# A change to a kernel

A Trainium2 kernel in raw Bass. Each change is traced through the code before it is run; then its result is given, and at the end why.

## The inputs

From the reference program:

~~~python
D_MODEL = 1024
BATCH = 1
SEQ = 512
DEPTH = 1
CHUNK = 64
DN_HEADS = 8
DN_HEAD_DIM = 128
DN_WIDTH = DN_HEADS * DN_HEAD_DIM
CONV_WIDTH = 4
AT_HEADS = 8
AT_HEAD_DIM = 64
AT_WIDTH = AT_HEADS * AT_HEAD_DIM
LEFT_CHUNKS = 8
BAND = LEFT_CHUNKS + 1
REL_CLIP = 256
N_EXPERTS = 64
TOP_K = 6
EXPERT_DIM = 256
SHARED_DIM = 256
ROUTED_SCALE = 2.5
MOE_BLOCK = 128
ALPHA = (2 * DEPTH) ** 0.25
BETA_INIT = (8 * DEPTH) ** -0.25
LN_EPS = 1e-5
RMS_EPS = 1e-6
L2_EPS = 1e-6
NEG_INF = -1e30
_IN_SPLITS = (DN_WIDTH, DN_WIDTH, DN_WIDTH, DN_WIDTH, DN_HEADS, DN_HEADS,
              AT_WIDTH, AT_WIDTH, AT_WIDTH, D_MODEL, D_MODEL)
IN_COLS = sum(_IN_SPLITS)
SPLIT_POINTS = tuple(int(v) for v in np.cumsum(_IN_SPLITS)[:-1])
kernel_name = "hybrid_deltanet_chunkattn_moe_deepnorm"
_drawn_inputs = setup_inputs
def setup_inputs(seed: int = 0) -> dict:
    key = jax.random.key(seed)
    ks = jax.random.split(key, 24)
    L, D = DEPTH, D_MODEL
    nrm = jax.random.normal
    dt = jnp.exp(jax.random.uniform(ks[4], (L, DN_HEADS)) * (math.log(0.1) - math.log(0.001))
                 + math.log(0.001))
    return {
        'x': nrm(ks[0], (BATCH, SEQ, D), jnp.float32),
        'w_in': nrm(ks[1], (L, D, IN_COLS), jnp.float32) * D ** -0.5,
        'conv_w': nrm(ks[2], (L, CONV_WIDTH, 3 * DN_WIDTH), jnp.float32) * CONV_WIDTH ** -0.5,
        'a_log': jnp.log(jax.random.uniform(ks[3], (L, DN_HEADS), jnp.float32, 1.0, 16.0)),
        'dt_bias': dt + jnp.log(-jnp.expm1(-dt)),
        'dn_norm_w': 1.0 + 0.02 * nrm(ks[5], (L, DN_HEAD_DIM), jnp.float32),
        'rel_table': 0.5 * nrm(ks[6], (L, AT_HEADS, 2 * REL_CLIP + 1), jnp.float32),
        'w_branch_a': nrm(ks[7], (L, DN_WIDTH, D), jnp.float32) * DN_WIDTH ** -0.5,
        'w_branch_b': nrm(ks[8], (L, AT_WIDTH, D), jnp.float32) * AT_WIDTH ** -0.5,
        'w_out': nrm(ks[9], (L, D, D), jnp.float32) * D ** -0.5 * BETA_INIT,
        'ln1_g': 1.0 + 0.02 * nrm(ks[10], (L, D), jnp.float32),
        'ln1_b': 0.02 * nrm(ks[11], (L, D), jnp.float32),
        'router_w': nrm(ks[12], (L, D, N_EXPERTS), jnp.float32) * D ** -0.5,
        'router_bias': 0.01 * nrm(ks[13], (L, N_EXPERTS), jnp.float32),
        'expert_w_gate_up': nrm(ks[14], (L, N_EXPERTS, D, 2 * EXPERT_DIM), jnp.float32) * D ** -0.5,
        'expert_w_down': nrm(ks[15], (L, N_EXPERTS, EXPERT_DIM, D), jnp.float32)
                         * EXPERT_DIM ** -0.5 * BETA_INIT,
        'shared_w_gate_up': nrm(ks[16], (L, D, 2 * SHARED_DIM), jnp.float32) * D ** -0.5,
        'shared_w_down': nrm(ks[17], (L, SHARED_DIM, D), jnp.float32) * SHARED_DIM ** -0.5 * BETA_INIT,
        'ln2_g': 1.0 + 0.02 * nrm(ks[18], (L, D), jnp.float32),
        'ln2_b': 0.02 * nrm(ks[19], (L, D), jnp.float32),
    }
def setup_inputs(seed=0):
    import zlib
    import numpy as np
    out = dict(_drawn_inputs(seed))
    spreads = {}
    factors = {'dn_norm_w': 2.776, 'ln2_g': 2.908, 'ln2_b': 2.842}
    for name, (base, spread) in spreads.items():
        noise = np.random.default_rng([zlib.crc32(name.encode()), seed]).standard_normal(out[name].shape)
        drawn = base * np.exp(spread * noise) if base else spread * noise
        out[name] = __import__('jax').numpy.asarray(drawn.astype(out[name].dtype))
    for name, factor in factors.items():
        out[name] = (out[name] * factor).astype(out[name].dtype)
    return out
~~~

## The kernel

This version passes the check below. Parts that the changes do not touch are left out, as marked.

~~~python
import itertools
from contextlib import ExitStack
import concourse.bass as bass
from concourse import mybir
F32 = mybir.dt.float32
F32R = mybir.dt.float32r
BF16 = mybir.dt.bfloat16
I32 = mybir.dt.int32
ALU = mybir.AluOpType
ACT = mybir.ActivationFunctionType
AX = mybir.AxisListType
P = 128
D = 1024
SEQ = 512
KC = D // P
TT = SEQ // P
HEADS = 8
# ... lines 18 to 22 left out
AW = AHEADS * AD
# ... lines 24 to 49 left out
AQ0 = BA0 + 2 * HEADS
AK0 = AQ0 + AW
AV0 = AK0 + AW
# ... lines 53 to 62 left out
    def sems(self, name, n):
        return [self.sem(f"{name}{i}") for i in range(n)]
def run_phase(nc, phase, *args):
    with ExitStack() as ctx:
        mem = Memory(nc, ctx)
# ... lines 68 to 70 left out
def setup_phase(nc, mem, T, ps, x, w_in, conv_w, a_log, dt_bias, dn_norm_w):
# ... lines 72 to 89 left out
    xs, xT, GT = T["x"], T["xT"], T["GT"]
# ... lines 91 to 95 left out
    w_head, w_ready, proj_done = T["w_head"], T["w_ready"], T["proj_done"]
    with nc.Block() as block:
        @block.sync
        def _(sp):
            for t in range(TT):
                sp.dma_start(xs[:, t, :], x[0, t * P:(t + 1) * P, :]).then_inc(x_in, 16)
            sp.dma_start(w_ba[:, :, :],
                         w_in[:, BA0:AQ0].rearrange("(c p) n -> p c n", p=P)).then_inc(ba_in, 16)
            for g, at in enumerate((Q0, K0, V0, Z0)):
                sp.dma_start(w_head[:, g, :, :], w_in[:, at:at + P].rearrange("(c p) n -> p c n", p=P)) \
                    .then_inc(w_ready[g], 16)
        @block.gpsimd
        def _(pool):
# ... lines 109 to 112 left out
            for i, value in enumerate((L2_EPS, RMS_EPS, LN_EPS)):
# ... lines 114 to 116 left out
            nc.gpsimd.affine_select(out=ident[:, :], in_=ident[:, :], compare_op=ALU.not_equal, fill=1.0,
                                    base=0, pattern=[[-1, P]], channel_multiplier=1).then_inc(const_ready, 1)
            nc.gpsimd.affine_select(out=upper[:, :], in_=ones[:, :], compare_op=ALU.is_ge, fill=0.0,
                                    base=0, pattern=[[1, P]], channel_multiplier=-1).then_inc(const_ready, 1)
            for l in range(LEVELS):
# ... lines 122 to 126 left out
                nc.gpsimd.affine_select(out=half, in_=half, compare_op=ALU.is_ge, fill=0.0, base=0,
# ... lines 128 to 130 left out
                nc.gpsimd.affine_select(out=half, in_=half, compare_op=ALU.is_ge, fill=0.0, base=b - 1,
# ... lines 132 to 135 left out
        def _(pe):
# ... lines 137 to 148 left out
            for t in range(TT):
                for c in range(KC):
                    mm = nc.tensor.matmul(ps[4][:, t * 16:t * 16 + 16], xT[:, c, t * P:(t + 1) * P], w_ba[:, c, :],
                                          start=(c == 0), stop=(c == KC - 1))
            mm.then_inc(ba_psum, 1)
            def projection(g):
                pe.wait_ge(w_ready[g], 16)
                for c in range(KC):
                    mm = nc.tensor.matmul(ps[g][:, :], w_head[:, g, c, :], xT[:, c, :], start=(c == 0), stop=(c == KC - 1))
                mm.then_inc(proj_done[g], 1)
# ... lines 159 to 165 left out
            nc.tensor.transpose(ps[7][0:HEADS * TT, 0:P], gw[:, 0, :], ident[:, :]).then_inc(gc_psum, 1)
        @block.scalar
        def _(act):
            act.dma_start(cw_rows[:, :], conv_w.rearrange("i (g c) -> (i g) c", c=P)).then_inc(small_in, 16)
            act.dma_start(bias_row[:, 0:HEADS], dt_bias[0:1, :].partition_broadcast(P)).then_inc(small_in, 16)
            act.dma_start(bias_row[:, HEADS:2 * HEADS], a_log[0:1, :].partition_broadcast(P)).then_inc(small_in, 16)
            act.dma_start(T["dn_w"][:, :], dn_norm_w.rearrange("a p -> p a")).then_inc(small_in, 16)
            for c in range(0, KC, 2):
                act.wait_ge(xT_psum, c + 1)
                nc.scalar.copy(xT[:, c, :], ps[c % 4][:, :]).then_inc(xT_copied, 1)
                act.wait_ge(xT_copied, c + 2)
            b_in = T["ba"][:, :].rearrange("p (t n) -> p n t", n=16)[:, 0:HEADS, :]
# ... lines 178 to 181 left out
            nc.scalar.activation(bias_row[:, 2 * HEADS:3 * HEADS], bias_row[:, HEADS:2 * HEADS],
# ... lines 183 to 193 left out
        def _(dve):
            for c in range(1, KC, 2):
                dve.wait_ge(xT_psum, c + 1)
                dve.wait_ge(xT_copied, c)
                nc.vector.tensor_copy(xT[:, c, :], ps[c % 4][:, :]).then_inc(xT_copied, 1)
# ... lines 199 to 204 left out
            a_in = T["ba"][:, :].rearrange("p (t n) -> p n t", n=16)[:, HEADS:2 * HEADS, :]
            v = lambda k: gw[:, k, :].rearrange("p (h t) -> p h t", t=TT)
            row = lambda k: bias_row[:, k * HEADS:(k + 1) * HEADS].unsqueeze(2).broadcast_to([P, HEADS, TT])
# ... lines 208 to 233 left out
            nc.vector.tensor_copy(T["gcT"][:, :], ps[7][0:HEADS * TT, 0:P]).then_inc(gc_ready, 1)
def delta_phase(nc, mem, T, ps, w_in, rel_table, rel_scratch, gc_rows, sums):
    S = mem.sem
    w_ready, proj_done = T["w_ready"], T["proj_done"]
# ... lines 238 to 280 left out
    xT, GT, cw, dnT, eps = T["xT"], T["GT"], T["cw"], T["dnT"], T["eps"]
    w_head = T["w_head"]
# ... lines 283 to 298 left out
    vb = mem.sb("vb", [P, TT, P])
    qdT = mem.sb("qdT", [P, TT, P])
    LTd = mem.sb("LT_diagonal", [P, TT, HB])
    LTo = mem.sb("LT_corner", [HB, TT, HB])
    QK = mem.sb("QK", [P, TT, P])
    LO = mem.sb("LO", [P, LEVELS - 1, TT, HB])
    X = mem.sb("X", [P, TT, HB])
    XT = mem.sb("XT", [P, TT, HB])
    Y = mem.sb("Y", [P, TT, HB])
    XF = mem.sb("XT_whole", [P, TT, P])
    unit = mem.sb("unit_blocks", [P, HB])
    level = mem.sb("level_blocks", [P, LEVELS - 1, HB])
    wTn = mem.sb("wTn", [P, TT, P])
    vn = mem.sb("vn", [P, TT, P])
    St = mem.sb("state", [P, 2, P])
    on = mem.sb("on", [P, TT, P])
    sq = mem.sb("sq_scratch", [P, 3, TT, P])
    osq = mem.sb("osq", [P, 4, TT])
    EXT = SEQ + P
    w_av = mem.sb("w_av", [P, KC, AW])
    w_pair = T["aoT"][:, :, :].rearrange("p j (b n) -> p (j b) n", n=P)
    tab = mem.sb("rel_tab", [AHEADS, 2 * CLIP + 1])
    ext = mem.sb("rel_ext", [AHEADS, EXT])
    bias, av, qkT = T["bias"], T["av"], T["qkT"]
    zero, zero_ready, zeroed = mem.sb("zero_rows", [P, D // 2]), S("zero_ready"), S("zeroed")
    tiles = lambda bank: bank[:, :].rearrange("p (n i) -> p n i", n=TT)
    halves = [slice(0, HB), slice(HB, P)]
    packed = lambda bank, part=slice(0, P): bank[part, 0:TT * HB].rearrange("p (n i) -> p n i", n=TT)
    per_tile = lambda col: col.unsqueeze(2).broadcast_to([P, TT, P])
    all_tiles = lambda m: m.unsqueeze(1).broadcast_to([P, TT, P])
    all_packed = lambda m: m.unsqueeze(1).broadcast_to([P, TT, HB])
    cols = [Q0, K0, V0, Z0]
    rows = gc_rows.rearrange("(h t) p -> h (t p)", t=TT)
    with nc.Block() as block:
        @block.sync
        def _(sp):
            def load(g, m):
                sp.dma_start(w_head[:, g, :, :], w_in[:, bass.ds(cols[g] + m * P, P)].rearrange(
                    "(c p) n -> p c n", p=P)).then_inc(w_ready[g], 16)
            def load_decays(m):
                sp.dma_start(gcr[:, :], rows[bass.ds(m, 1), :].partition_broadcast(P)).then_inc(gcr_in, 16)
            sp.dma_start(gc_rows[:, :], T["gcT"][:, :]).then_inc(gc_out, 16)
            sp.dma_start(tab[:, :], rel_table).then_inc(rel_in, 16)
            sp.wait_ge(gc_out, 16)
            load_decays(0)
            for g in range(4):
                sp.wait_ge(proj_done[g], 1)
                load(g, 1)
            sp.wait_ge(d_ready, 1)
            sp.wait_ge(egr_ready, 1)
            load_decays(1)
            sp.wait_ge(rel_built, 2)
            sp.dma_start(rel_scratch[:, :], ext[:, :]).then_inc(rel_out, 16)
            sp.wait_ge(rel_out, 16)
            for h in range(AHEADS):
                window = bass.AP(tensor=rel_scratch.tensor, offset=h * EXT, ap=[[1, P], [1, SEQ]])
                sp.dma_start(bias[:, h, :], window).then_inc(bias_in, 16)
            sp.dma_start(w_av[:, :, :], w_in[:, AV0:GA0].rearrange("(c p) n -> p c n", p=P)).then_inc(av_in, 16)
            for g, at in enumerate((AQ0, AK0)):
                sp.dma_start(w_pair[:, g * KC:(g + 1) * KC, :], w_in[:, at:at + P].rearrange(
                    "(c p) n -> p c n", p=P)).then_inc(aq_in[g], 16)
            with sp.Fori(2, HEADS) as m:
                for g in range(4):
                    sp.wait_ge(proj_done[g], m)
                    load(g, m)
                    if g == 1:
                        sp.wait_ge(d_ready, m)
                        sp.wait_ge(egr_ready, m)
                        load_decays(m)
            sp.wait_ge(zero_ready, 1)
            for a in sums:
# ... lines 370 to 375 stand in the diff
            def projection(g, c, head1, bank):
                if c == 0:
                    pe.wait_ge(w_ready[g], 16 * head1)
                mm = nc.tensor.matmul(bank[:, :], w_head[:, g, c, :], xT[:, c, :],
                                      start=(c == 0), stop=(c == KC - 1))
                if c == KC - 1:
                    mm.then_inc(proj_done[g], 1)
            for g in range(2, 4):
                for c in range(KC):
                    projection(g, c, 1, ps[g])
            def attention_product(g, c):
                if c == 0:
                    if g == 0:
                        pe.wait_ge(tap_done[2][3], HEADS)
                        pe.wait_ge(av_in, 16)
                    elif g == 1:
                        pe.wait_ge(silu_done[3], HEADS)
                    else:
                        pe.wait_ge(av_ready[g - 2], 1)
                    if g >= TT:
                        pe.wait_ge(aq_in[g - TT], 16)
                if g < TT:
                    mm = nc.tensor.matmul(ps[g % 2][:, :], xT[:, c, g * P:(g + 1) * P], w_av[:, c, :],
                                          start=(c == 0), stop=(c == KC - 1))
                else:
                    mm = nc.tensor.matmul(ps[g % 2][:, :], w_pair[:, (g - TT) * KC + c, :], xT[:, c, :],
                                          start=(c == 0), stop=(c == KC - 1))
                if c == KC - 1:
                    mm.then_inc(av_psum[g] if g < TT else aq_psum[g - TT], 1)
            def block_products(bank, left, right):
                for n in range(TT):
                    for part in halves:
                        mm = nc.tensor.matmul(bank[part, n * HB:(n + 1) * HB], left(part, n), right(part, n),
                                              start=True, stop=True)
                return mm
            def body(h, fillers):
                now = h + 1
                groups = 4 if fillers else TT + 2
                queue = [(g, c) for g in range(groups) for c in range(KC)]
                def fill(n):
                    for _ in range(min(n, len(queue))):
                        g, c = queue.pop(0)
                        if not fillers:
                            attention_product(g, c)
                            continue
                        if c == 0:
                            if g == 0:
                                pe.wait_ge(tap_done[2][3], now)
                            elif g == 1:
                                pe.wait_ge(silu_done[3], now)
                            elif g == 2:
                                pe.wait_ge(tap_done[0][3], now + 1)
                            else:
                                pe.wait_ge(tap_done[1][3], now + 1)
                        projection(g, c, now + 1, ps[g % 2])
                pe.wait_ge(silu_done[1], now)
                for n in range(TT):
                    mm = nc.tensor.transpose(ps[3][:, n * P:(n + 1) * P], ch[:, 1, n * P:(n + 1) * P], ident[:, :])
                mm.then_inc(tok_psum[1], 1)
                for n in range(TT):
                    at = slice(n * P, (n + 1) * P)
                    mm = nc.tensor.matmul(ps[5][:, at], ch[:, 1, at], ch[:, 1, at], start=True, stop=True)
                mm.then_inc(kk_psum, 1)
                pe.wait_ge(silu_done[0], now)
                for n in range(TT):
                    at = slice(n * P, (n + 1) * P)
                    mm = nc.tensor.matmul(ps[7][:, at], ch[:, 1, at], ch[:, 0, at], start=True, stop=True)
                mm.then_inc(kq_psum, 1)
                for g, bank in ((0, 2), (2, 4)):
                    pe.wait_ge(silu_done[g], now)
                    for n in range(TT):
                        mm = nc.tensor.transpose(ps[bank][:, n * P:(n + 1) * P], ch[:, g, n * P:(n + 1) * P], ident[:, :])
                    mm.then_inc(tok_psum[g], 1)
                fill(8)
# ... lines 450 to 452 left out
                fill(1)
                for l in range(1, LEVELS - 1):
# ... lines 455 to 460 left out
                    fill(1)
# ... lines 462 to 469 left out
                    fill(1)
# ... lines 471 to 476 left out
                fill(1)
# ... lines 478 to 483 left out
                fill(1)
# ... lines 485 to 489 left out
                for n in range(TT):
# ... lines 491 to 498 left out
                    fill(1)
# ... lines 500 to 509 left out
                    fill(1)
                fill(3)
# ... lines 512 to 515 left out
                fill(len(queue))
            pe.wait_ge(tap_done[2][3], 1)
            pe.wait_ge(silu_done[3], 1)
            with pe.Fori(0, HEADS - 1) as h:
                body(h, True)
            body(HEADS - 1, False)
        @block.gpsimd
        def _(pool):
# ... lines 524 to 541 left out
            with pool.Fori(0, HEADS - 1) as h:
                body(h, False)
            body(HEADS - 1, True)
# ... lines 545 to 547 left out
        def _(act):
            def silus(h, head1, first):
# ... lines 550 to 552 left out
                act.wait_ge(proj_done[3], head1)
# ... lines 554 to 616 left out
            with act.Fori(0, HEADS - 1) as h:
                body(h, False)
            body(HEADS - 1, True)
# ... lines 620 to 625 left out
        def _(dve):
            def tap(g, k, head1, first=False):
                if k == 0:
                    dve.wait_ge(proj_done[g], head1)
# ... lines 630 to 638 left out
            def take_taps(h, head1):
                nc.vector.tensor_copy(cwh[:, :], cw[:, :].rearrange("p (k h) -> p k h", h=HEADS)[:, :, h]).then_inc(cwh_ready, 1)
# ... lines 641 to 696 left out
                dve.wait_ge(egr_ready, now)
                nc.vector.tensor_tensor(qdT[:, :, :].rearrange("p n i -> p (n i)"), ch[:, 0, :], egr[:, :],
                                        ALU.mult).then_inc(q_scaled, 1)
                dve.wait_ge(qsq_ready, now)
                nc.vector.tensor_scalar(qterm[:, :], ssq[:, 0:TT], RMS_EPS * P * P, RMS_EPS * P * P * L2_EPS,
                                        ALU.mult, ALU.add).then_inc(qterm_ready, 1)
                for l in range(1, LEVELS - 1):
                    dve.wait_ge(z_psum[l], now)
                    dve.wait_ge(x_ready[l - 1], now)
                    nc.vector.tensor_tensor(X[:, :, :], X[:, :, :], packed(ps[2]), ALU.subtract).then_inc(x_ready[l], 1)
                    dve.wait_ge(zt_psum[l], now)
                    dve.wait_ge(xt_ready[l - 1], now)
                    if l < LEVELS - 2:
                        nc.vector.tensor_tensor(XT[:, :, :], XT[:, :, :], packed(ps[3]), ALU.subtract).then_inc(xt_ready[l], 1)
                    else:
                        nc.vector.tensor_tensor(XF[halves[0], :, 0:HB], XT[halves[0], :, :], packed(ps[3], halves[0]),
                                                ALU.subtract)
                        nc.vector.tensor_tensor(XF[halves[1], :, HB:P], XT[halves[1], :, :], packed(ps[3], halves[1]),
                                                ALU.subtract).then_inc(xt_ready[l], 1)
                    if not last and l in (1, 2):
                        if l == 1:
                            dve.wait_ge(q_scaled, now)
                        tap(0, 2 * l - 2, now + 1)
                        tap(0, 2 * l - 1, now + 1)
                        if l == 2:
                            decays(h + 1, now + 1)
                    if not last and l in (4, 5):
                        tap(1, 2 * l - 8, now + 1)
                        tap(1, 2 * l - 7, now + 1)
                for n in range(TT):
                    if n < TT - 1:
                        dve.wait_ge(s_psum[n], now)
                        if n == 0:
                            nc.vector.tensor_copy(St[:, 0, :], ps[6][:, 0:P]).then_inc(s_ready[0], 1)
                        else:
                            dve.wait_ge(s_ready[n - 1], now)
                            nc.vector.scalar_tensor_tensor(out=St[:, n % 2, :], in0=St[:, (n - 1) % 2, :],
                                                           scalar=hc[:, 4, n:n + 1], in1=ps[6][:, 0:P],
                                                           op0=ALU.mult, op1=ALU.add).then_inc(s_ready[n], 1)
                    if not last and n in (2, 3):
                        tap(2, 2 * n - 4, now + 1)
                        tap(2, 2 * n - 3, now + 1)
                dve.wait_ge(osq_ready, now)
                dve.wait_ge(qterm_ready, now)
                nc.vector.tensor_tensor(osq[:, 1, :], osq[:, 0, :], qterm[:, :], ALU.add).then_inc(osum_ready, 1)
                dve.wait_ge(ro_ready, now)
                nc.vector.tensor_tensor(on[:, :, :], tiles(ps[7]), per_tile(osq[:, 3, :]), ALU.mult).then_inc(o_ready, 1)
                dve.wait_ge(ot_psum, now)
                dve.wait_ge(silu_done[3], now)
                nc.vector.scalar_tensor_tensor(out=dnT[:, h, :], in0=ps[6][:, :], scalar=T["dn_w"][:, 0:1], in1=zs[:, :],
                                               op0=ALU.mult, op1=ALU.mult).then_inc(dn_done, 1)
            with dve.Fori(0, HEADS - 1) as h:
                body(h, False)
            body(HEADS - 1, True)
def attention_phase(nc, mem, T, ps, w_in):
    S = mem.sem
    pair_in = mem.sems("pair_in", 2)
    pair_psum = mem.sems("pair_psum", 2)
    qk_ready = mem.sems("qk_ready", 2)
    hi_ready = S("hi_ready")
    sc_psum = mem.sems("sc_psum", 2)
    sc_ready = mem.sems("sc_ready", 2)
    nm_ready = mem.sems("nm_ready", 2)
    ex_ready = mem.sems("ex_ready", 2)
    rs_ready = mem.sems("rs_ready", 2)
    pr_ready = mem.sems("pr_ready", 2)
    pt_psum = mem.sems("pt_psum", 2)
    pt_ready = mem.sems("pt_ready", 2)
    pv_psum = S("pv_psum")
    ao_ready = S("ao_ready")
# ... lines 767 to 772 stand in the diff
    PACKED = 10 * P
    sc = mem.sb("scores", [P, 2, 2, PACKED])
    small = mem.sb("softmax_small", [P, 2, 3, 2 * TT])
    PT = mem.sb("weightsT", [P, 2, 2, SEQ])
    cols = [AQ0, AK0]
    ORDER = (3, 2, 1, 0)
    turn_of = lambda n: TT - 1 - n
    def rows_of(j, e, n):
        return sc[:, j % 2, e, START[n]:START[n] + (n + 1) * P]
# ... lines 782 to 790 stand in the diff
        @block.gpsimd
# ... lines 792 to 799 stand in the diff
                for full, high, low in both:
                    nc.gpsimd.tensor_tensor(low[:, at, :].bitcast(F32R), full[:, at, :], high[:, at, :], ALU.subtract)
        @block.tensor
# ... lines 803 to 812 stand in the diff
                for e in range(2):
                    at = slice(AD * e, AD * e + AD)
                    done = TT * j + turn_of(n)
                    if n == ORDER[0] and e == 0 and j:
                        for g in range(2):
                            pe.wait_ge(qk_ready[g], j)
                    if done:
                        pe.wait_ge(sc_ready[e], done)
                    nc.tensor.matmul(ps[2 + e][:, 0:(n + 1) * P], qk[j % 2][at, 0, n * P:(n + 1) * P],
                                     qk[j % 2][at, 1, 0:(n + 1) * P], start=True, stop=True).then_inc(sc_psum[e], 1)
            def transposes(j, kt):
                for e in range(2):
                    done = TT * j + kt
                    pe.wait_ge(pr_ready[e], TT * j + TT)
                    if done:
                        pe.wait_ge(pt_ready[e], done)
                    for n in range(kt, TT):
                        mm = nc.tensor.transpose(ps[4 + e][:, n * P:(n + 1) * P], rows_of(j, e, n)[:, kt * P:(kt + 1) * P],
                                                 ident[:, :])
                    mm.then_inc(pt_psum[e], 1)
            def values(j, kt):
                for e in range(2):
                    at = slice(AD * e, AD * e + AD)
                    pe.wait_ge(pt_ready[e], TT * j + kt + 1)
                    if kt == 0 and j >= 2:
                        pe.wait_ge(ao_ready, j - 1)
                    mm = nc.tensor.matmul(ps[6 + j % 2][at, kt * P:SEQ], av[:, kt, j * P + AD * e:j * P + AD * e + AD],
                                          PT[:, kt % 2, e, kt * P:SEQ], start=(kt == 0), stop=(kt == TT - 1))
                mm.then_inc(pv_psum, 1)
            def fill(queue, n):
                for _ in range(min(n, len(queue))):
                    projection(*queue.pop(0))
# ... lines 845 to 851 stand in the diff
                transposes(j, 0)
                if ahead:
                    scores(j + 1, 3)
                fill(queue, 4)
                values(j, 0)
                if ahead:
                    scores(j + 1, 2)
                transposes(j, 1)
                fill(queue, 4)
                values(j, 1)
                if ahead:
                    scores(j + 1, 1)
                transposes(j, 2)
                fill(queue, 4)
                if ahead:
                    scores(j + 1, 0)
                values(j, 2)
                transposes(j, 3)
                fill(queue, 4)
                values(j, 3)
        @block.scalar
        def _(act):
            def take(j, g):
                act.wait_ge(pair_psum[g], j)
                if g == 0:
                    nc.scalar.mul(qk[j % 2][:, 0, :], ps[0][:, :], AD ** -0.5).then_inc(qk_ready[0], 1)
                else:
                    nc.scalar.copy(qk[j % 2][:, 1, :], ps[1][:, :]).then_inc(qk_ready[1], 1)
            def exponentials(j, n):
                for e in range(2):
                    act.wait_ge(nm_ready[e], TT * j + turn_of(n) + 1)
                    s = e * TT + n
                    nc.scalar.activation(rows_of(j, e, n), rows_of(j, e, n), ACT.Exp, bias=small[:, j % 2, 0, s:s + 1],
                                         accum_out=small[:, j % 2, 1, s:s + 1]).then_inc(ex_ready[e], 1)
            def weights(j, kt):
                for e in range(2):
                    act.wait_ge(pt_psum[e], TT * j + kt + 1)
                    done = TT * j + kt - 1
                    if done > 0:
                        act.wait_ge(pv_psum, done)
                    nc.scalar.copy(PT[:, kt % 2, e, kt * P:SEQ], ps[4 + e][:, kt * P:SEQ]).then_inc(pt_ready[e], 1)
            for n in ORDER:
                exponentials(0, n)
            for g in range(2):
                take(1, g)
            for j in range(PAIRS):
                ahead = j + 1 < PAIRS
                weights(j, 0)
                if ahead:
                    exponentials(j + 1, 3)
                weights(j, 1)
                if ahead:
                    exponentials(j + 1, 2)
                if j + 2 < PAIRS:
                    take(j + 2, 0)
                weights(j, 2)
                if ahead:
                    exponentials(j + 1, 1)
                    exponentials(j + 1, 0)
                weights(j, 3)
                if j + 2 < PAIRS:
                    take(j + 2, 1)
                act.wait_ge(pv_psum, TT * j + TT)
                nc.scalar.copy(aoT[:, j, :], ps[6 + j % 2][:, :]).then_inc(ao_ready, 1)
        @block.vector
        def _(dve):
            def biased(j, n):
                L = (n + 1) * P
                count = TT * j + turn_of(n) + 1
                for e in range(2):
                    dve.wait_ge(sc_psum[e], count)
# ... lines 923 to 931 left out
            def scaled(j, n):
# ... lines 933 to 937 left out
                for e in range(2):
                    s = e * TT + n
                    dve.wait_ge(rs_ready[e], count)
                    nc.vector.tensor_scalar(rows_of(j, e, n), rows_of(j, e, n), small[:, j % 2, 2, s:s + 1], None,
                                            ALU.mult).then_inc(pr_ready[e], 1)
            for j in range(PAIRS):
# ... lines 944 to 951 left out
def mix_phase(nc, mem, T, ps, w_in, w_a, w_b, w_out, ln_g, ln_b, x1_rows, router_w, router_bias, ws_gu):
    at = T["at"]
# ... lines 954 to 964 left out
        mem.sems(n, TT) for n in ("st_done", "ag_done", "ln_ln", "ln_rs", "ln_m", "ln_done"))
# ... lines 966 to 975 left out
    xs, xT, dnT, aoT, ident, upper, eps = (T[n] for n in ("x", "xT", "dnT", "aoT", "ident", "upper", "eps"))
# ... lines 977 to 1002 left out
    sources = [(w_in, GA0, KC), (w_a, 0, KC), (w_in, GB0, KC), (w_b, 0, AW // P)]
# ... lines 1004 to 1012 left out
    with nc.Block() as block:
# ... lines 1014 to 1059 left out
        def _(pe):
            def body(i, first):
                for p in range(2):
                    for k in range(4):
# ... lines 1064 to 1071 left out
                        for c in range(n):
                            for part, (w, x) in enumerate([(wh, xh), (wh, xl), (wl, xh)]):
# ... lines 1074 to 1088 left out
            def logits(t):
                pe.wait_ge(x1t_ready[t], 2)
                for c in range(KC):
                    mm = nc.tensor.matmul(ps[2 * t][:, 0:NE], xT[:, c, tile(t)], wr[:, c, :], start=(c == 0), stop=(c == KC - 1))
                mm.then_inc(lg_psum[t], 1)
            def shared_steps():
                for lo, hi in ((0, P), (P, 3 * P), (3 * P, SEQ)):
                    for g in range(4):
                        for c in range(KC):
                            mm = nc.tensor.matmul(shared_bank[g][:, lo:hi], wg[:, c, tile(g)], xT[:, c, lo:hi],
# ... lines 1099 to 1103 left out
            def fill(n):
                for _ in itertools.islice(steps, n):
                    pass
# ... lines 1107 to 1123 left out
            fill(32)
            turn_x1(TT - 1)
            fill(3)
            logits(TT - 1)
            fill(6)
# ... lines 1129 to 1139 left out
            fill(23)
            for part in range(PARTS):
# ... lines 1142 to 1147 left out
                if part < PARTS - 1:
                    fill(4)
            mm.then_inc(list_psum, 1)
            fill(3)
# ... lines 1152 to 1156 left out
            fill(96)
        @block.scalar
        def _(act):
# ... lines 1160 to 1169 left out
            def copy_x1(t, half):
                act.wait_ge(x1t_psum[t], half + 1)
                nc.scalar.copy(xT[:, half * KC // 2:(half + 1) * KC // 2, tile(t)],
# ... lines 1173 to 1242 left out
        def _(dve):
# ... lines 1244 to 1320 left out
            nc.vector.tensor_copy(xT[:, KC // 2:KC, tile(TT - 1)],
# ... lines 1322 to 1381 left out
def experts_phase(nc, mem, T, ps, x1_rows, sums, w_down, ln_g, ln_b, out):
    STEPS = 2 * GROUP
    PAIRS = STEPS // 2
# ... lines 1385 to 1387 left out
    at = T["at"]
    col_ready = mem.sems("col_ready", PAIRS)
# ... lines 1390 to 1416 left out
        mem.sems(n, TT) for n in ("fst", "fag", "fll", "frs", "flm", "fld", "out_done"))
# ... lines 1418 to 1420 left out
    gate, h, hT = (at(n, [P, 2, P], "front", 1024 * k) for k, n in enumerate(("gate", "hidden", "hiddenT")))
# ... lines 1422 to 1425 left out
    gate_o, h_o, hT_o = (at(n, [P, P], "qkT", 512 * k) for k, n in enumerate(("over_gate", "over_hidden", "over_hiddenT")))
    col2, col_o, col2_o = (at(n, [P, w], "qkT", 1536 + 32 * k, I32) for k, (n, w) in enumerate(
# ... lines 1428 to 1435 left out
    odd_sums = T["xT"][:, :, :].rearrange("p (t a) n -> p t (a n)", t=TT)
# ... lines 1437 to 1446 left out
    with nc.Block() as block:
# ... lines 1448 to 1472 left out
        def _(pool):
            last_token, last_row = pool.to_reg(SEQ - 1), pool.to_reg(SUMS - 1)
            def gather(i, q):
                for a in range(2):
                    pool.wait_ge(xt_psum[2 * q + a], i)
                nc.gpsimd.tensor_copy(col[:, q:q + 1], tok_idx[:, bass.ds(PAIRS * i + q, 1)]).then_inc(col_ready[q], 1)
# ... lines 1479 to 1558 left out
        def _(pe):
            def transposes(i, q, a, first=False):
                pe.wait_ge(gathered[q], 16 * i + 16)
                if not first:
                    before, then_ = (q - 1) % PAIRS, i + (q - 1) // PAIRS + 1
# ... lines 1564 to 1586 left out
            def later(i, s, last=False):
# ... lines 1588 to 1591 left out
                with pe.If(start < end):
                    with pe.Fori(start, end) as j:
# ... lines 1594 to 1596 left out
                        pe.wait_ge(xt_ready[2 * (q % PAIRS) + a], i + (q // PAIRS + 1))
# ... lines 1598 to 1640 left out
            def turn(i, first=False, last=False, shared_too=False):
                for s in range(STEPS):
                    gate_up(i, s, first and s < 2)
                    if not (last and s >= STEPS - 2):
                        q = s // 2 + 1
                        transposes(i + q // PAIRS, q % PAIRS, s % 2)
# ... lines 1647 to 1711 left out
        def _(dve):
# ... lines 1713 to 1729 left out
            def turn(i, first=False, last=False, shared_too=False):
                for s in range(STEPS):
# ... lines 1732 to 1734 left out
                    if not (last and s >= STEPS - 2):
                        q = s // 2 + 1
                        copy_x(i + q // PAIRS, q % PAIRS, s % 2)
# ... lines 1738 to 1747 left out
                                                           op1=ALU.add).then_inc(sd_done, 1)
            for a in range(2):
                copy_x(0, 0, a)
            turn(0, first=True)
            with dve.Fori(1, SHARED_TURN) as i:
                turn(i)
            turn(SHARED_TURN, shared_too=True)
            with dve.Fori(SHARED_TURN + 1, TURNS - 1) as i:
                turn(i)
            turn(TURNS - 1, last=True)
            dve.wait_ge(ln_in, 32)
            for t in range(TT):
                dve.wait_ge(sums_in[1][t], 16)
                dve.wait_ge(even_added[t], 1)
                nc.vector.tensor_tensor(xs[:, t, :], xs[:, t, :], odd_sums[:, t, :], ALU.add).then_inc(odd_added[t], 1)
                dve.wait_ge(odd_added[t], 1)
                for half in range(2):
                    nc.vector.bn_stats(stats[:, t, half, :], xs[:, t, half * HALF:(half + 1) * HALF]).then_inc(st_done[t], 1)
                dve.wait_ge(st_done[t], 2)
                nc.vector.bn_aggr(mv[:, t, 0:2], stats[:, t, :, :]).then_inc(ag_done[t], 1)
                dve.wait_ge(ag_done[t], 1)
                nc.vector.scalar_tensor_tensor(out=xs[:, t, :], in0=xs[:, t, :], scalar=mv[:, t, 0:1], in1=g_row[:, :],
                                               op0=ALU.subtract, op1=ALU.mult).then_inc(ln_m[t], 1)
                dve.wait_ge(ln_m[t], 1)
                dve.wait_ge(ln_rs[t], 1)
                nc.vector.scalar_tensor_tensor(out=xs[:, t, :], in0=xs[:, t, :], scalar=mv[:, t, 3:4], in1=b_row[:, :],
                                               op0=ALU.mult, op1=ALU.add).then_inc(ln_done[t], 1)
def program(nc, x, w_in, conv_w, a_log, dt_bias, dn_norm_w, rel_table, w_branch_a, w_branch_b, w_out, ln1_g, ln1_b,
            router_w, router_bias, expert_w_gate_up, expert_w_down, shared_w_gate_up, shared_w_down, ln2_g, ln2_b,
            out):
    with ExitStack() as ctx:
        mem = Memory(nc, ctx)
        ps = [ctx.enter_context(nc.psum_tensor(f"bank{i}", [P, 512], F32)) for i in range(8)]
        T = {
            "ident": mem.sb("ident", [P, P]),
            "upper": mem.sb("upper", [P, P]),
            "ones": mem.sb("ones", [P, P]),
            "eps": mem.sb("eps", [P, 3]),
            "x": mem.sb("x_rows", [P, TT, D]),
            "xT": mem.sb("xT", [P, KC, SEQ]),
        }
        front_start = nc.sbuf_base
        branches = ctx.enter_context(ExitStack())
        front = Memory(nc, branches)
        T |= {
            "masks": front.sb("masks", [P, LEVELS, P]),
            "GT": front.sb("gate_table", [P, HEADS, 6, TT]),
            "gate_work": front.sb("gate_work", [P, 6, HEADS * TT]),
            "bias_row": front.sb("bias_row", [P, 3 * HEADS]),
            "w_ba": front.sb("w_ba", [P, KC, 2 * HEADS]),
            "ba": front.sb("ba", [P, TT * 2 * HEADS]),
            "cw_rows": front.sb("cw_rows", [CONV * 3 * HEADS, P]),
            "cw": front.sb("cw", [P, CONV * 3 * HEADS]),
            "dn_w": front.sb("dn_w", [P, 1]),
            "gcT": front.sb("gc_by_row", [HEADS * TT, P]),
        }
        region_dnT = nc.sbuf_base
        T["dnT"] = front.sb("dnT", [P, HEADS, SEQ])
        region_aoT = nc.sbuf_base
        T["aoT"] = front.sb("aoT", [P, AHEADS // 2, SEQ])
        w_in, conv_w, rel_table = w_in[0], conv_w[0], rel_table[0]
        rel_scratch = nc.dram_tensor("rel_scratch", [AHEADS, SEQ + P], F32, kind="Internal").ap()
        gc_rows = nc.dram_tensor("gc_rows", [HEADS * TT, P], F32, kind="Internal").ap()
        x1_rows = nc.dram_tensor("x1_rows", [SEQ, D], F32, kind="Internal").ap()
        sums = [nc.dram_tensor(f"sum_rows{n}", [SUMS, D // 2], F32, kind="Internal").ap() for n in range(2)]
        attention = ctx.enter_context(ExitStack())
        shared = Memory(nc, attention)
        region_av = nc.sbuf_base
        T["av"] = shared.sb("av", [P, TT, AW])
        region_qkT = nc.sbuf_base
        T["qkT"] = shared.sb("attn_qk", [P, 2, SEQ])
# ... lines 1819 to 1825 stand in the diff
        heads.close()
        parts = ctx.enter_context(ExitStack())
        split = Memory(nc, parts)
# ... lines 1829 to 1834 stand in the diff
        T["w_t"] = split.sb("w_tile", [P, 4 * KC, P])
        T["w_hi"], T["w_lo"] = split.sb("w_hi", [P, 2, KC, P]), split.sb("w_lo", [P, 2, KC, P])
        T["aoh"], T["aol"] = split.sb("aoh", [P, AW // P, SEQ]), split.sb("aol", [P, AW // P, SEQ])
        def at(name, shape, where, offset=0, dt=F32):
            return nc.alloc_sbuf_tensor_at(name, shape, dt, offset=region[where] + offset)
        T["at"] = at
        for n, before in zip(("w_hi", "w_lo", "aoh", "aol", "end"), ("w_t", "w_hi", "w_lo", "aoh", "aol")):
            region[n] = region[before] + 4 * KC * P * (4 if before == "w_t" else 2)
        for n, size in (("dnl", 4 * HEADS * SEQ), ("dnh", 8 * HEADS * SEQ), ("xl", 12 * HEADS * SEQ), ("xh", 16 * HEADS * SEQ)):
            region[n] = after_splits - size
        T["wgu"] = [at(f"expert_gu{k}", [P, KC, 2 * ED], n) for k, n in enumerate(("xh", "xl", "dnh", "dnl"))]
        T["wdn"] = [at(f"expert_down{k}", [P, ED // P, D], n) for k, n in enumerate(("w_hi", "w_lo", "aoh", "aol"))]
        T["shared_hT"] = at("shared_hT", [P, ED // P, SEQ], "bias", 12288)
        T["xg"] = at("gathered_x", [P, GROUP, D], "dnT")
        T["over_from"], T["tok_idx"], T["tok_over"], T["row_idx"], T["slot_w"], T["col"] = (
            at(n, s, "end", o, dt) for n, s, o, dt in (
                ("over_from", [1, NE + 1], 1088, I32), ("tok_idx", [P, NE // 2], 1376, I32),
                ("tok_over", [P, LISTS - NE], 1504, I32), ("row_idx", [P, LISTS], 1728, I32),
                ("slot_w", [P, LISTS], 2208, F32), ("tok_col", [P, GROUP], 2688, I32)))
        T["gu_in"], T["dn_in"] = mem.sems("gu_in", GROUP), mem.sems("dn_in", GROUP)
        T["gathered"] = mem.sems("gathered", GROUP)
        def load_gu(sp, s, e, free=None):
            part = expert_w_gate_up[0][bass.ds(e, 1)].rearrange("e (p c) n -> p (e c) n", p=P)
            if free:
                free()
            for n in range(GU_PARTS):
                at = slice(n * KC // GU_PARTS, (n + 1) * KC // GU_PARTS)
                sp.dma_start(T["wgu"][s][:, at, :], part[:, at, :]).then_inc(T["gu_in"][s], 16)
        def load_down(sp, s, e, free=None):
            part = expert_w_down[0][bass.ds(e, 1)].rearrange("e (c p) n -> p (e c) n", p=P)
            if free:
                free()
            sp.dma_start(T["wdn"][s][:, :, :], part).then_inc(T["dn_in"][s], 16)
        T["load_gu"], T["load_down"] = load_gu, load_down
        run_phase(nc, mix_phase, T, ps, w_in, w_branch_a[0], w_branch_b[0], w_out[0], ln1_g[0:1, :], ln1_b[0:1, :],
                  x1_rows, router_w[0], router_bias[0:1, :], shared_w_gate_up[0])
        run_phase(nc, experts_phase, T, ps, x1_rows, sums, shared_w_down[0], ln2_g[0:1, :], ln2_b[0:1, :], out)
_INS = ["x", "w_in", "conv_w", "a_log", "dt_bias", "dn_norm_w", "rel_table", "w_branch_a", "w_branch_b", "w_out",
        "ln1_g", "ln1_b", "router_w", "router_bias", "expert_w_gate_up", "expert_w_down", "shared_w_gate_up",
        "shared_w_down", "ln2_g", "ln2_b"]
_OUTS = [((1, SEQ, D), "float32")]
def kernel(**inputs):
    import numpy as _np
    import concourse.bacc as _bacc
    from concourse import mybir as _mybir
    from concourse.bass_utils import run_bass_kernel_spmd as _run
    nc = _bacc.Bacc("TRN2", target_bir_lowering=False, num_devices=1)
    arrays, args = {}, []
    for name in _INS:
        a = _np.ascontiguousarray(inputs[name])
        arrays[f"in_{name}_dram"] = a
        args.append(nc.dram_tensor(f"in_{name}_dram", a.shape, _mybir.dt.from_np(a.dtype), kind="ExternalInput").ap())
    for i, (shape, dtype) in enumerate(_OUTS):
        dt = _mybir.dt.from_np(_np.dtype(dtype))
        args.append(nc.dram_tensor(f"out_{i}_dram", shape, dt, kind="ExternalOutput").ap())
    program(nc, *args)
    r = _run(nc, [arrays], core_ids=[0])
    got = tuple(r.results[0][f"out_{i}_dram"] for i in range(len(_OUTS)))
    return got[0]
~~~

## The check

Each version is built for the chip and then run in the instruction-level simulator with its race detector on. The run must end, and the outputs must be finite and agree with the reference within bounds. A version can fail by a data race, a semaphore race, a deadlock, NaN or inf, wrong values, a read of memory that it has not written, or a refusal by the build. The simulator fills memory that was never written with NaN and refuses most reads of bytes that still belong to an earlier tile.

## Change 1, to the kernel above

~~~diff
--- before.py
+++ after.py
@@ -370,6 +370,10 @@
                 n = a.shape[0] // P
                 sp.dma_start(a.rearrange("(n p) c -> p n c", p=P),
                              zero[:, :].unsqueeze(1).broadcast_to([P, n, D // 2])).then_inc(zeroed, 16)
+            for g, at in enumerate((AQ0, AK0)):
+                sp.wait_ge(proj_done[g], HEADS)
+                sp.dma_start(w_head[:, g, :, :], w_in[:, at + P:at + 2 * P].rearrange(
+                    "(c p) n -> p c n", p=P)).then_inc(T["pair1_in"][g], 16)
             sp.wait_ge(zeroed, 32)
         @block.tensor
         def _(pe):
@@ -767,6 +771,7 @@
     PAIRS = AHEADS // 2
     ident, xT, aoT = T["ident"], T["xT"], T["aoT"]
     w_pair = mem.sb("w_pair", [P, 2, KC, P])
+    w_pair1, pair1_in = T["w_pair1"], T["pair1_in"]
     av, bias = T["av"], T["bias"]
     qk = [T["qkT"], mem.sb("attn_qk_odd", [P, 2, SEQ])]
     START = [0, P, 3 * P, 6 * P]
@@ -782,9 +787,9 @@
     with nc.Block() as block:
         @block.sync
         def _(sp):
-            for j in range(1, PAIRS):
+            for j in range(2, PAIRS):
                 for g in range(2):
-                    if j > 1:
+                    if j > 2:
                         sp.wait_ge(pair_psum[g], j - 1)
                     sp.dma_start(w_pair[:, g, :, :], w_in[:, cols[g] + j * P:cols[g] + (j + 1) * P].rearrange(
                         "(c p) n -> p c n", p=P)).then_inc(pair_in[g], 16)
@@ -792,8 +797,12 @@
         def _(pool):
             both = ((xT, T["xh"], T["xl"]), (T["dnT"], T["dnh"], T["dnl"]))
             step = KC // PAIRS
+            for g in range(2):
+                pool.wait_ge(pair_psum[g], 1)
             for j in range(PAIRS):
                 at = slice(j * step, (j + 1) * step)
+                for e in range(2):
+                    pool.wait_ge(pr_ready[e], TT * max(j, 1))
                 for full, high, _ in both:
                     nc.gpsimd.tensor_copy(high[:, at, :].bitcast(F32R), full[:, at, :]).then_inc(hi_ready, 1)
                 pool.wait_ge(hi_ready, 2 * j + 2)
@@ -803,10 +812,13 @@
         def _(pe):
             def projection(j, g, c):
                 if c == 0:
-                    pe.wait_ge(pair_in[g], 16 * j)
-                    if j > 1:
+                    if j == 1:
+                        pe.wait_ge(pair1_in[g], 16)
+                    else:
+                        pe.wait_ge(pair_in[g], 16 * (j - 1))
                         pe.wait_ge(qk_ready[g], j - 1)
-                mm = nc.tensor.matmul(ps[g][:, :], w_pair[:, g, c, :], xT[:, c, :], start=(c == 0), stop=(c == KC - 1))
+                w = w_pair1 if j == 1 else w_pair
+                mm = nc.tensor.matmul(ps[g][:, :], w[:, g, c, :], xT[:, c, :], start=(c == 0), stop=(c == KC - 1))
                 if c == KC - 1:
                     mm.then_inc(pair_psum[g], 1)
             def scores(j, n):
@@ -845,7 +857,7 @@
             queue = [(1, g, c) for g in range(2) for c in range(KC)]
             for n in ORDER:
                 scores(0, n)
-            fill(queue, 2 * KC)
+                fill(queue, 2 * KC // TT)
             for j in range(PAIRS):
                 queue = [(j + 2, g, c) for g in range(2) for c in range(KC)] if j + 2 < PAIRS else []
                 ahead = j + 1 < PAIRS
@@ -1819,7 +1831,9 @@
         region_bias = nc.sbuf_base
         T["bias"] = shared.sb("rel_bias", [P, AHEADS, SEQ])
         heads = ctx.enter_context(ExitStack())
+        region_w_head = nc.sbuf_base
         T["w_head"] = Memory(nc, heads).sb("w_head", [P, 4, KC, P])
+        T["pair1_in"] = mem.sems("pair1_in", 2)
         T["w_ready"], T["proj_done"] = mem.sems("w_ready", 4), mem.sems("proj_done", 4)
         run_phase(nc, setup_phase, T, ps, x, w_in, conv_w, a_log, dt_bias, dn_norm_w)
         run_phase(nc, delta_phase, T, ps, w_in, rel_table, rel_scratch, gc_rows, sums)
@@ -1829,6 +1843,7 @@
         T["xh"], T["xl"] = split.sb("xh", [P, KC, SEQ]), split.sb("xl", [P, KC, SEQ])
         T["dnh"], T["dnl"] = split.sb("dnh", [P, HEADS, SEQ]), split.sb("dnl", [P, HEADS, SEQ])
         after_splits = nc.sbuf_base
+        T["w_pair1"] = nc.alloc_sbuf_tensor_at("w_pair1", [P, 2, KC, P], F32, offset=region_w_head)
         run_phase(nc, attention_phase, T, ps, w_in)
         region = {"front": front_start, "dnT": region_dnT, "aoT": region_aoT, "av": region_av, "qkT": region_qkT,
                   "bias": region_bias, "w_t": after_splits}
~~~

### Trace

1. Hunks in order.
   - delta `sp`: two DMAs into `w_head[:, 0:2]` after `proj_done[g] >= HEADS`, counted on `pair1_in[g]`.
   - attention names: `w_pair1`, `pair1_in`.
   - attention `sp`: loop starts at j=2, guard is `j > 2`; touches `w_pair`, `pair_in`, `pair_psum`.
   - attention `pool`: waits on `pair_psum[g]` and on `pr_ready[e]` before writing xh/xl/dnh/dnl.
   - attention `pe`, `projection`: j=1 takes `w_pair1`, others `w_pair` with `16 * (j - 1)`; banks 0 and 1.
   - attention `pe`, opening: `fill(queue, 2 * KC // TT)` moves inside the ORDER loop.
   - `program`: `region_w_head`, two semaphores, and `w_pair1` placed at `region_w_head`.

2. Delta DMA: is `w_head[:, g]` free when it is overwritten? `proj_done[g]` rises once per head. Heads 0 and 1 to 7 are projected by setup (or the early delta loop for g=2,3) and by `body(h, True)` for h=0..6, whose `projection(g, c, now + 1, ...)` covers head1 = 2..8. So `proj_done[0]` and `proj_done[1]` end at 8. The wait for HEADS = 8 comes after the last matmul reading `w_head[:, g]`, and that matmul itself waited for `w_ready[g] >= 128`, so the previous load(g, 7) has landed. WAR and WAW are closed by `sp.wait_ge(proj_done[g], HEADS)`.

3. Can that wait hang? It stands after the `Fori(2, HEADS)` loop and after the zero DMAs. The increments to 8 occur in PE's trip h=6, which needs head 7's weights, loaded at m=7 with `proj_done >= 7`, and the earlier `av_in`/`aq_in` loads. All of these are issued before the new wait. Nothing after it is needed in delta except SP's own `zeroed` wait. No cycle.

4. Source columns: `at + P:at + 2 * P` with at = AQ0, AK0 gives columns 128..255 of Q and K. The old load for j=1 was `cols[g] + j * P` to `cols[g] + (j + 1) * P` with cols = [AQ0, AK0]. Same slice and same "(c p) n -> p c n" layout.

5. Who writes `w_pair1`? No write uses that name; the bytes come through `w_head`. `w_head` is [P, 4, 8, 128] fp32 = 16384 bytes per partition, g stride 4096 bytes. `w_pair1` is [P, 2, 8, 128], g stride also 4096, at `region_w_head = nc.sbuf_base` taken right before the `w_head` allocation. The preceding `rel_bias` is 16384 bytes, so no odd padding arises there. Hence `w_pair1[:, g, c, :]` names exactly `w_head[:, g, c, :]`. The bytes were written by the DMA, so no NaN is read provided nothing writes between.

6. What else occupies those bytes? After `heads.close()`, `xh` is the first allocation of `split`: [P, 8, 512] fp32 = 16384 bytes, so it covers old `w_head` exactly. `w_pair1` g=0 lies on xh c=0,1 and g=1 on xh c=2,3. Allocation writes nothing. `after_splits` is later, so `w_pair`, `sc`, `PT` and the rest start above `dnl`. The only printed writer of xh in attention is pool.

7. Pool against PE: the first write is `tensor_copy(high[:, at, :]...)` at j=0, c=0..1. Before it come `pool.wait_ge(pair_psum[0], 1)` and `pair_psum[1], 1`. Each is incremented by the c=7 matmul of `projection(1, g, 7)`. The Trainium skill says matmuls complete in program order and that engine-attached increments fire on completion, so all 16 reads of `w_pair1` are finished. Both g are waited for before any j, so j=1 (c=2,3) is covered also.

8. Is the DMA in flight across the phase end visible to PE? SP does not wait for it, but PE does: `pe.wait_ge(pair1_in[g], 16)` at c=0 of each g. One DMA per semaphore, 16 increments, so 16 means fully landed. `pair1_in` belongs to the outer `mem`, like `w_ready`, which setup increments and delta reads for g=2,3 with no SP wait at setup's end. Lines 68 to 70, the phase's end, are left out; the semaphore outlives the phase on the printed scope.

9. Pool's `pr_ready` waits: TT * max(j, 1) gives 4, 4, 8, 12 for j = 0..3. `scaled(j, n)` adds one per e and n, and PE's `pe.wait_ge(pr_ready[e], TT * j + TT)` expects 4, 8, 12, 16. So 12 is reached. Does any attention engine wait on pool? `hi_ready` is waited on only by pool in the printed lines; left-out DVE lines 923 to 951 are not printed in full, but pool's product, the split halves, is used in the mix phase. `hi_ready` thresholds 2j+2 remain matched by two copies per j. No cycle found.

10. Attention SP: trips j=2, 3. j=2 loads at once into `w_pair`, which has no earlier reader. j=3 waits `pair_psum[g] >= 2`, met by projection(2, g, 7). Counts: `pair_in[g]` = 16 after j=2, 32 after j=3. PE waits 16*(2-1) = 16 and 16*(3-1) = 32. They agree. j=3 is issued only after j=2 was consumed, so increments cannot mix on one semaphore.

11. PE banks at j=2: `pe.wait_ge(qk_ready[g], j - 1)` is retained in the else branch: 1 for j=2 (after `take(1, g)`), 2 for j=3. For j=1, banks 0 and 1 are first uses in the phase.

12. Interleaved opening: the queue holds 16 items, 4 per turn. Turn n=3: scores, then g=0 c=0..3; n=2: g=0 c=4..7 (pair_psum[0]=1); n=1 and n=0 finish g=1. Does a score matmul with start=True break the open group in bank 0 or 1? Scores write `ps[2 + e]`, banks 2 and 3; the Trainium skill confines a first matmul's clear to its own bank. So the partial sums survive.

13. Deadlock in the opening: scores(0, 2) waits `sc_ready[e] >= 1` from DVE's biased step on scores(0, 3). ACT runs four `exponentials(0, n)` and only then `take(1, g)` on `pair_psum`. PE's fills wait only for `pair1_in`, a DMA already issued. No engine needs a fill before a score. The `qk_ready` waits in scores(1, 3) come after all 16 fills.

14. Names and operands: `T["pair1_in"]` is set before delta runs, `T["w_pair1"]` before attention. `w_pair1` is an fp32 SBUF stationary operand with [128, 128] slices, like `w_pair`. `alloc_sbuf_tensor_at` over a live `xh` is the same kind of placement as `expert_gu0`. Two extra semaphores persist; the total cannot be formed from the printed lines. No SBUF growth: the alias sits inside xh.

15. Weighing: the riskiest new access is PE reading `w_pair1` in bytes that also belong to `w_head` and `xh`. `pe.wait_ge(pair1_in[g], 16)` closes it against the DMA and `pool.wait_ge(pair_psum[g], 1)` against the overwrite. No fault was found; the remaining doubts are the aliasing under another name and the semaphore total. The forecast is that it should pass.

Verdict before the run: it passes the check (chance of passing: 87 in 100).

### Result

The version read memory that it had not written, or went out of bounds.

~~~text
RuntimeError: Attempt to read data for sbuf tensor w_pair1_1494 (id: 70) accessed memory that's potentially conflicting with
  - w_head (line 59, 
~~~

## Trying a fix

The message names a read of `w_pair1` whose bytes still belong to `w_head`; it is cut after `line 59`, a left-out line that likely is the allocation helper. In the delta phase `sp` writes `w_head[:, g, :, :]`. The attention phase then reads those bytes as `w[:, g, c, :]` with `w = w_pair1`, a second tensor placed at `region_w_head`, which nothing has written. Right addresses and a full `pair1_in[g]` do not make the new tensor the owner. The change's DMA destination set this off. The repair must write and read under one tensor: place `w_pair1` before the delta phase and load through it. Reading `w_head` instead would use a tensor after `heads.close()`; writing through a placed alias follows `T["wgu"]`. No other placed tensor of the change has this slip.

~~~diff
--- before.py
+++ after.py
@@ -373,5 +373,5 @@
             for g, at in enumerate((AQ0, AK0)):
                 sp.wait_ge(proj_done[g], HEADS)
-                sp.dma_start(w_head[:, g, :, :], w_in[:, at + P:at + 2 * P].rearrange(
+                sp.dma_start(T["w_pair1"][:, g, :, :], w_in[:, at + P:at + 2 * P].rearrange(
                     "(c p) n -> p c n", p=P)).then_inc(T["pair1_in"][g], 16)
             sp.wait_ge(zeroed, 32)
@@ -1834,4 +1834,5 @@
         region_w_head = nc.sbuf_base
         T["w_head"] = Memory(nc, heads).sb("w_head", [P, 4, KC, P])
+        T["w_pair1"] = nc.alloc_sbuf_tensor_at("w_pair1", [P, 2, KC, P], F32, offset=region_w_head)
         T["pair1_in"] = mem.sems("pair1_in", 2)
         T["w_ready"], T["proj_done"] = mem.sems("w_ready", 4), mem.sems("proj_done", 4)
@@ -1844,5 +1845,4 @@
         T["dnh"], T["dnl"] = split.sb("dnh", [P, HEADS, SEQ]), split.sb("dnl", [P, HEADS, SEQ])
         after_splits = nc.sbuf_base
-        T["w_pair1"] = nc.alloc_sbuf_tensor_at("w_pair1", [P, 2, KC, P], F32, offset=region_w_head)
         run_phase(nc, attention_phase, T, ps, w_in)
         region = {"front": front_start, "dnT": region_dnT, "aoT": region_aoT, "av": region_av, "qkT": region_qkT,
~~~

The DMA and the matmuls now name one tensor, so the bytes change owner when they are loaded. Each `g` slice has the same address in both tensors, and `proj_done[g] >= HEADS` still guards it. PE may still read groups 2 and 3 of `w_head` meanwhile, on bytes beyond `w_pair1`. Counts and space stay the same. The risks are the earlier placement beside a live tensor and a fault that the stopped run hid; a pass is likely. Chance of passing: 85 in 100.

The patched version passed the check.

The run confirms that loading and reading through `w_pair1` removes the refusal; the patched version was not run on a chip. Addresses, bytes and waits are unchanged, so the patch only quiets the check while the program does the same as before. It gives up nothing of the prefetch. The three edits ran together, so none is proven alone. That `line 59` is the allocation helper is a guess at a left-out line.

## Why change 1 failed

The deciding rule stands in the check's own text: the simulator refuses most reads of bytes that still belong to an earlier tile. The refused read shows that ownership follows the tensor through which the bytes were written, not the address. Before the change, j = 1 was loaded into `w_pair` and read as `w_pair`.

A chip has no such names. Both tensors start at one address with a g stride of 4096 bytes, and the Trainium skill's DMA page states that only the full 16 means all data has landed, which `pe.wait_ge(pair1_in[g], 16)` demands. From the code, only the checker objects.

The trace in hindsight. Step 5 held the facts and stopped short of the deciding question: "No write uses that name; the bytes come through `w_head`", then "so no NaN is read provided nothing writes between". It tested only for NaN, although the check states a second refusal. The DMA's destination against the matmul's operand showed the mismatch before any run.

Step 14's comparison with `expert_gu0` holds for the placement only and does not clear the read: `load_gu` writes `T["wgu"][s]`, so that alias is written under its own name before use.

Step 3 has a harmless false detail: in the printed lines PE's trip h=6 does not need the `av_in` and `aq_in` loads, which only `attention_product` waits for, in `body(HEADS - 1, False)`. Step 15 lists "the aliasing under another name" as a doubt, yet the trace still forecasts a pass.

The counts hold on recount: `pair_in` 16 and 32, `pr_ready` 4, 4, 8, 12, and `w_pair1` covering 8192 bytes per partition.

To carry over. When a change writes bytes through one tensor and reads them through a second tensor placed over those bytes, check that the write before the read uses the reader's name; for most reads, correct bytes and a full semaphore wait do not satisfy this simulator.
